# A change to a kernel

A Trainium2 kernel in raw Bass. Each change is traced through the code before it is run; then its result is given, and at the end why.

## The inputs

From the reference program:

~~~python
D_MODEL = 1024
BATCH = 1
SEQ = 128
DEPTH = 2
DEC_BATCH = 1
DEC_SEQ = 512
PAST_LEN = 128
GRID_W = 64
HEAD_DIM = 64
N_BRANCH = 4
BRANCH_DIM = D_MODEL // N_BRANCH
NA_HEADS = BRANCH_DIM // HEAD_DIM
NA_WIN_H = 8
NA_WIN_W = 16
NA_QCOLS = 16
NA_KCOLS = 32
SWA_Q_HEADS = BRANCH_DIM // HEAD_DIM
SWA_KV_HEADS = 2
SWA_WINDOW = 128
SWA_BLOCK = 128
FNET_GROUPS = 4
FNET_GROUP_DIM = BRANCH_DIM // FNET_GROUPS
DIFF_HEADS = 4
DIFF_V_DIM = BRANCH_DIM // DIFF_HEADS
DIFF_QK_DIM = DIFF_V_DIM // 2
D_FF = ((-(-8 * D_MODEL // 3)) + 255) // 256 * 256
Q_BLOCK = 128
ROPE_BASE = 10000.0
NORM_EPS = 1e-6
NEG_INF = -1e30
NA_W = NA_HEADS * HEAD_DIM
SWA_QW = SWA_Q_HEADS * HEAD_DIM
SWA_KW = SWA_KV_HEADS * HEAD_DIM
FNET_W = FNET_GROUPS * FNET_GROUP_DIM
DIFF_QKW = DIFF_HEADS * 2 * DIFF_QK_DIM
DIFF_VW = DIFF_HEADS * DIFF_V_DIM
SPLIT_SIZES = (NA_W, NA_W, NA_W, SWA_QW, SWA_KW, SWA_KW, FNET_W, DIFF_QKW, DIFF_QKW, DIFF_VW)
kernel_name = "hybrid_flow_prefix_step"
~~~

The reference program's inputs, by name, type and shape:

~~~text
x_prompt: float32 [1, 128, 1024]
x_sample: float32 [1, 512, 1024]
cache_na_kv: float32 [1, 2, 2, 128, 4, 64]
cache_swa_kv: float32 [1, 2, 2, 128, 2, 64]
cache_diff_kv: float32 [1, 2, 2, 128, 4, 64]
c: float32 [1, 1024]
c_ctx: float32 [1024]
norm1_g: float32 [2, 1024]
norm2_g: float32 [2, 1024]
ada_w: float32 [2, 1024, 6144]
ada_b: float32 [2, 6144]
w_in: float32 [2, 1024, 2304]
na_rpb: float32 [2, 4, 15, 31]
swa_sink: float32 [2, 4]
diff_lambda: float32 [2, 4, 32]
diff_subln_g: float32 [2, 64]
w_branch: float32 [2, 4, 256, 1024]
w_gate: float32 [2, 1024, 4096]
b_gate: float32 [2, 4096]
w_o: float32 [2, 1024, 1024]
w_ffn_in: float32 [2, 1024, 5632]
w_ffn_out: float32 [2, 2816, 1024]
final_norm_g: float32 [1024]
~~~

## The kernel

This version passes the check below. Parts that the changes do not touch are left out, as marked.

~~~python
from contextlib import ExitStack
import math
import numpy as np
import concourse.bass as bass
from concourse import mybir
F32 = mybir.dt.float32
F32R = mybir.dt.float32r
ALU = mybir.AluOpType
ACT = mybir.ActivationFunctionType
AX = mybir.AxisListType
P = 128
DM = 1024
KD = DM // P
NCTX, NLAT = 128, 512
T = NCTX + NLAT
TH = T // 2
TILES = T // P
L = 2
DFF = 2816
HD = 64
GRID_W = 64
PAST = 128
KEYS = NLAT + PAST
EPS = 1e-6
SC_HEAD = HD ** -0.5
SC_DIFF = 32 ** -0.5
NA_Q, SWA_Q, DIFF_Q, NA_K, DIFF_K, SWA_K = 0, 2, 4, 6, 8, 11
IN_A, IN_B = 10, 8
QK = IN_A + 2
V_NA, V_SWA, V_DIFF, FU = 0, 256, 384, 640
NBR = 4
FA, FB = 12, 10
N_GATE = KD * NBR
SLOTS = (IN_A + IN_B, N_GATE, KD, 2 * FA, KD, 2 * FB, KD)
SLOT0 = [sum(SLOTS[:i]) for i in range(8)]
CHUNKS = (IN_A + IN_B, 2 * N_GATE, KD, 2 * FA, KD, 2 * FB, KD)
D0 = [sum(CHUNKS[:i]) // 2 for i in range(8)]
UNITS = (KD, KD + 2, KD, KD, FA, KD, FB)
PER_SLOT = SLOT0[7] // 2
PER_DR = D0[7]
W_IN, GATE, W_O, FF_A, OUT_A, FF_B, OUT_B = range(7)
ADA_A, DFT, ADA_B = 16, 4, 32
PER_SM = (ADA_A + DFT + ADA_B) // 2
LOCAL = {"PER_V": 190, "PER_ATT": 64}
UNITS_T = [("na", h, 0) for h in range(4)] + [("swa", h, 0) for h in range(4)] + \
          [("df", h, c) for h in range(4) for c in range(2)]
NU, NF, NC = 16, 12, 4
WARM = {0: 7, 2: 3, 4: 4}
V_N1, V_N2, V_ADAB, V_BG, V_SINK, V_SUBG, V_LAM, V_LI, NV = 0, 8, 16, 64, 96, 100, 164, 292, 294
C_ID, C_ONE, C_RS, C_RD, C_CB, C_SB, C_C1, C_S1, NCC = [i * P for i in range(9)]
def build(nc, xT, ada, win, wgu, wo, wff, wfa, wfb, vec, cond, fgv, cst, rope, dft, bias, ckT, cvt,
          yT, okT, ovt):
    with ExitStack() as ctx:
        def sb(name, shape, dt=F32, stack=ctx):
            return stack.enter_context(nc.sbuf_tensor(name, shape, dt))
        def sem(name):
            return ctx.enter_context(nc.semaphore(name))
# ... lines 58 to 63 left out
        small = sb("small", [P, 2, KD * P])
        con = sb("con", [P, NCC])
        rp = sb("rp", [P, 4, NLAT])
        vc = sb("vc", [P, NV])
        cd = sb("cd", [P, KD, 2])
        fg = sb("fg", [P, KD])
# ... lines 70 to 77 left out
        with ExitStack() as s1:
            H = sb("H", [P, 2, KD, T], F32R, s1)
        with ExitStack() as s1:
            prob = sb("prob", [P, 4, KEYS + 1], F32, s1)
            bt = sb("bt", [P, 3, KEYS], F32, s1)
            ck = sb("ck", [P, 5, PAST], F32, s1)
            cv = sb("cv", [P, 640], F32, s1)
            otm = sb("otm", [P, TILES, 768], F32, s1)
            yf = sb("yf", [P, 2, T], F32, s1)
        ft = prob[:, :, :].rearrange("p a b -> p (a b)")[:, 0:2048].rearrange("p (c s t) -> p c s t", c=2, s=2)
        ftp = prob[:, :, :].rearrange("p a b -> p (a b)")[:, 2048:2560].rearrange("p (c s t) -> p c s t", c=2, s=2)
        sb("region1", [P, 11008])
        with ExitStack() as s1:
            qk = sb("qk", [P, QK, T], F32, s1)
            sp = sb("sp", [P, 2, KEYS + 1], F32, s1)
            pts = sb("pts", [P, 2, KEYS], F32, s1)
            tm = sb("tm", [P, TILES, IN_B * P], F32, s1)
        with ExitStack() as s1:
            BR = sb("BR", [P, 2, KD, T], F32R, s1)
            sb("pad", [P, 16], F32, s1)
            mg = sb("mg", [P, KD, T], F32, s1)
        with ExitStack() as s1:
            G = sb("G", [P, 2, FA, T], F32R, s1)
        lp = [ctx.enter_context(nc.psum_tensor(f"lp{i}", [P, 2, 512], F32)) for i in range(2)]
        ss = [ctx.enter_context(nc.psum_tensor(f"ss{i}", [P, 2, 512], F32)) for i in range(2)]
        pt = lp[0][:, :, :].rearrange("p a b -> p (a b)")
        sflat = [t[:, :, :].rearrange("p a b -> p (a b)") for t in ss]
        def halves(ap):
            return ap.rearrange("p (h t) -> p h t", h=2)
        ld_x, ld_c, ld_v = sem("ld_x"), sem("ld_c"), sem("ld_v")
        ld_w = [sem(f"ld_w{i}") for i in range(2)]
        ld_s = [sem(f"ld_s{i}") for i in range(2)]
        ld_b = [sem(f"ld_b{i}") for i in range(3)]
        ld_k = sem("ld_k")
        st_k, st_y = sem("st_k"), sem("st_y")
        w_hi = [sem(f"w_hi{i}") for i in range(2)]
        w_lo = [sem(f"w_lo{i}") for i in range(2)]
        small_used = [sem(f"small_used{i}") for i in range(2)]
        lin = [sem(f"lin{i}") for i in range(2)]
        drained = [sem(f"drained{i}") for i in range(2)]
# ... lines 118 to 136 left out
        SPLITS = (KD, KD, KD, KD, KD, FA, FB)
        SP0 = [sum(SPLITS[:i]) for i in range(8)]
        PER_SPL = SP0[7]
        PER_VF = 1 + 4 * KD
# ... lines 141 to 143 left out
            def __init__(self, eng, s):
                self.eng, self.s, self.base, self.n, self.kept = eng, s, 0, 0, []
            def mark(self, ins):
                self.n += 1
                ins.then_inc(self.s, 1)
            def wait(self):
                self.eng.wait_ge(self.s, self.base + self.n)
            def step(self, ins):
                self.mark(ins)
                self.wait()
            def enter(self, i, per):
                self.kept.append((self.base, self.n))
                self.base, self.n = self.base + self.n + i * per, 0
            def leave(self, times, per):
                assert self.n == per, (self.n, per)
                self.base, n = self.kept.pop()
                self.n = n + times * per
        def plan(seq):
            turn, combs, f = {}, [], 0
            for u, (_, (kind, _, c)) in enumerate(seq):
                if kind != "df" or c == 1:
                    turn.setdefault(u + 3, []).append((u, f))
                    f += 1
                combs.append(sum(1 for _, (k, _, c2) in seq[:u + 1] if k == "df" and c2 == 1))
            return turn, combs
        block = ctx.enter_context(nc.Block())
        @block.sync
        def _(sy):
            for started in (*w_lo, *small_used, *lin, *drained, tmw, o_out, pt_out, turned, pv_done):
                sy.sem_inc(started, 1)
            sy.dma_start(cd[:], cond).then_inc(ld_c, 16)
            sy.dma_start(con[:], cst).then_inc(ld_c, 16)
            sy.dma_start(vc[:], vec[0]).then_inc(ld_v, 16)
            sy.dma_start(x[:], xT).then_inc(ld_x, 16)
            sy.dma_start(rp[:], rope).then_inc(ld_c, 16)
            sy.dma_start(fg[:], fgv).then_inc(ld_c, 16)
            def weight(l, stage, src, j, s, skip=0):
                n = l * PER_SLOT + SLOT0[stage] // 2 + j
                sy.wait_ge(w_lo[s], 1 + n)
                sy.dma_start(wst[:, s, 0:UNITS[stage] * P], src[l, 2 * j + s + skip]).then_inc(ld_w[s], 16)
            def little(l, first, src, j, s):
                sy.wait_ge(small_used[s], 1 + l * PER_SM + first // 2 + j)
                sy.dma_start(small[:, s, :], src).then_inc(ld_s[s], 16)
            with sy.Fori(0, L) as l:
                with sy.Fori(0, ADA_A // 2) as j:
                    for s in range(2):
                        little(l, 0, ada[l, 2 * j + s], j, s)
                with sy.Fori(0, (IN_A + IN_B) // 2) as j:
                    for s in range(2):
                        weight(l, W_IN, win, j, s)
                for j in range(2):
                    for s in range(2):
                        little(l, ADA_A, dft[2 * j + s], j, s)
                sy.wait_ge(lin[1], 1 + l * PER_DR + D0[GATE])
                sy.dma_start(ck[:], ckT[l]).then_inc(ld_k, 16)
                sy.dma_start(cv[:], cvt[l]).then_inc(ld_k, 16)
                for s in range(2):
                    weight(l, GATE, wgu, 0, s)
                sy.wait_ge(tmw, 1 + (l + 1) * IN_B)
                for n, c in enumerate((NA_K, NA_K + 1, DIFF_K, DIFF_K + 1, SWA_K)):
                    sy.dma_start(okT[l, :, n], qk[:, c, 0:NCTX]).then_inc(st_k, 16)
                sy.dma_start(ovt[l], tm[:, 0, 0:640]).then_inc(st_k, 16)
                with sy.Fori(0, 4) as i:
                    for h in range(4):
                        if h < 2:
                            sy.wait_ge(s_pre, l * 5 * NU + NU + i * NU - NU + h + 3)
                        else:
                            sy.wait_ge(s_pre, l * 5 * NU + NU + i * NU + h - 1)
                        sy.dma_start(bt[:, h % 2, :], bias[l, i, h]).then_inc(ld_b[h % 2], 16)
                    sy.dma_start(bt[:, 2, :], bias[l, i, 4]).then_inc(ld_b[2], 16)
                def smalls(j):
                    for s in range(2):
                        little(l, ADA_A + DFT, ada[l, 2 * j + s + ADA_A], j, s)
                smalls(0)
                with sy.Fori(1, N_GATE // 2) as j:
                    for s in range(2):
                        weight(l, GATE, wgu, j, s)
                    smalls(j)
                for stage, src in ((W_O, wo), (FF_A, wff), (OUT_A, wfa), (FF_B, wff), (OUT_B, wfb)):
                    with sy.Fori(0, SLOTS[stage] // 2) as j:
                        for s in range(2):
                            weight(l, stage, src, j, s, 2 * FA if stage == FF_B else 0)
                sy.wait_ge(drained[1], 1 + (l + 1) * PER_DR)
                sy.wait_ge(drained[0], 1 + (l + 1) * PER_DR)
                sy.dma_start(vc[:], vec[(l + 1) % L]).then_inc(ld_v, 16)
            for k in range(KD):
                sy.wait_ge(fin, k + 1)
                sy.dma_start(yT[:, k, :], x[:, k, :]).then_inc(st_y, 16)
            sy.wait_ge(st_y, 16 * KD)
            sy.wait_ge(st_k, 16 * 6 * L)
            sy.wait_ge(ld_v, 16 * (L + 1))
        @block.gpsimd
        def _(pool):
            pool.wait_ge(ld_c, 64)
            def split_weights(l, stage, j, s):
                n = l * PER_SLOT + SLOT0[stage] // 2 + j
                w = UNITS[stage] * P
                pool.wait_ge(ld_w[s], 16 * (n + 1))
                if stage == GATE and not isinstance(j, int):
                    pool.wait_ge(lin[1], 1 + l * PER_DR + D0[GATE] + 2 * j + s - 1)
                else:
                    pool.wait_ge(lin[s], 1 + l * PER_DR + D0[stage] + j)
                pool.tensor_tensor(wr[:, s, 0, 0:w], wst[:, s, 0:w], con[:, C_ONE:C_ONE + 1].to_broadcast([P, w]), ALU.mult).then_inc(w_hi[s], 1)
                pool.wait_ge(w_hi[s], n + 1)
                pool.tensor_tensor(wr[:, s, 1, 0:w], wst[:, s, 0:w], wr[:, s, 0, 0:w].bitcast(F32),
                                   ALU.subtract).then_inc(w_lo[s], 1)
            with pool.Fori(0, L) as l:
                with pool.Fori(0, SLOTS[W_IN] // 2) as j:
                    for s in range(2):
                        split_weights(l, W_IN, j, s)
                for s in range(2):
                    split_weights(l, GATE, 0, s)
                with pool.Fori(0, 2) as i:
                    pool.wait_ge(roped, (l + 1) * 7)
                    for s in range(2):
                        pool.wait_ge(s_ready, l * 5 * NU + (2 * i + s) * NU + (1 - s))
                        pool.tensor_copy(qs[:, s, :, :], qk[:, 0:6, bass.ds(NCTX + (2 * i + s) * P, P)])\
                            .then_inc(staged, 1)
                with pool.Fori(1, SLOTS[GATE] // 2) as j:
                    for s in range(2):
                        split_weights(l, GATE, j, s)
                for stage in (W_O, FF_A, OUT_A, FF_B, OUT_B):
                    with pool.Fori(0, SLOTS[stage] // 2) as j:
                        for s in range(2):
                            split_weights(l, stage, j, s)
        @block.tensor
        def _(pe):
            def product(out, w, act, k, first, last):
                for i, (wi, ai) in enumerate(((0, 0), (0, 1), (1, 0))):
                    for h in range(2):
                        mm = pe.matmul(out[:, h, 0:TH], w[wi], act[:, ai, k, h * TH:(h + 1) * TH],
                                       start=first and i == 0, stop=last and i == 2)
                return mm
            def chunk(l, stage, j, s, act, kk, unit0=0, c=None, pair=None):
                pair = s if pair is None else pair
                pe.wait_ge(drained[pair], 1 + l * PER_DR + D0[stage] + (j if c is None else c))
                for n, k in enumerate(kk):
                    w = [wr[:, s, i, (unit0 + n) * P:(unit0 + n + 1) * P] for i in range(2)]
                    mm = product(lp[pair], w, act, k, n == 0, n == len(kk) - 1)
                mm.then_inc(lin[pair], 1)
            def weights(l, stage, j, s):
                pe.wait_ge(w_lo[s], 1 + l * PER_SLOT + SLOT0[stage] // 2 + j + 1)
            def ada_chunk(l, first, j, s, col):
                pe.wait_ge(ld_s[s], 16 * (l * PER_SM + first // 2 + j + 1))
                for k in range(KD):
                    mm = pe.matmul(ss[1][:, 0, col], small[:, s, k * P:(k + 1) * P], cd[:, k, :],
                                   start=(k == 0), stop=(k == KD - 1))
                mm.then_inc(small_used[s], 1)
            def norm_sum(n):
                pe.wait_ge(sqs, n)
                for h in range(2):
                    mm = pe.matmul(ss[0][:, h, 0:TH], ones, sqacc[:, h * TH:(h + 1) * TH], start=True, stop=True)
                mm.then_inc(nsum, 1)
            def warm(times):
                for _ in range(times):
                    pe.matmul(lp[1][:, 0, HD:512], ident, con[:, 0:512 - HD], start=True, stop=True)
            def attend(seq, u0, f0, comb0):
                turn, combs = plan(seq)
                if seq[0][0] is not None:
                    pe.wait_ge(o_out, 1 + f0)
                    warm(WARM[0])
                for u in range(len(seq) + 5):
                    if u < len(seq):
# ... lines 307 to 326 left out
                        else:
                            q = qs[p0:p0 + n, t, qc, :]
                            pe.matmul(out[:, 0:NLAT], q, qk[p0:p0 + n, kc, NCTX:T], start=True, stop=True)
                            mm = pe.matmul(out[:, NLAT:KEYS], q, ck[p0:p0 + n, cc, :], start=True, stop=True)
                        mm.then_inc(s_ready, 1)
                        if t is not None:
                            warm(WARM.get(u + 1, 0))
                    for v, f in turn.get(u - 1, ()):
# ... lines 335 to 339 left out
                        for j in js:
                            val = tm[:, 0, v0:v0 + 64] if t is None else \
                                cv[:, v0:v0 + 64] if j == 4 else tm[:, 1 + j, v0:v0 + 64]
                            mm = pe.matmul(lp[1][:, f % 2, 0:64], pts[:, f % 2, j * P:(j + 1) * P], val,
                                           start=(j == js[0]), stop=(j == 4))
                        mm.then_inc(pv_done, 1)
                    for v, f in turn.get(u, ()):
                        t, (kind, h, c) = seq[v]
                        if kind == "df":
                            pe.wait_ge(s_comb, comb0 + combs[v])
                        else:
                            pe.wait_ge(s_exp, u0 + v + 1)
                        pe.wait_ge(pt_out, 1 + f0 + f)
                        src = prob[:, v % 4, :]
                        for j in (4,) if t is None else range(5):
                            mm = pe.transpose(pt[:, j * P:(j + 1) * P], src[:, j * P:(j + 1) * P], ident)
                        mm.then_inc(t_done, 1)
            pe.wait_ge(ld_c, 64)
            pe.wait_ge(cond_ready, 1)
            with pe.Fori(0, L) as l:
                with pe.Fori(0, ADA_A // 2) as j:
                    for s in range(2):
                        ada_chunk(l, 0, j, s, bass.ds(2 * (2 * j + s), 2))
                norm_sum(l * 2 * KD + KD)
                with pe.Fori(0, IN_A // 2) as j:
                    pe.wait_ge(split, l * PER_SPL + KD)
                    for s in range(2):
                        weights(l, W_IN, j, s)
                        chunk(l, W_IN, j, s, H, range(KD))
                with pe.Fori(0, IN_B // 2) as j:
                    for s in range(2):
                        weights(l, W_IN, j + IN_A // 2, s)
                        chunk(l, W_IN, j + IN_A // 2, s, H, range(KD))
                    for s in range(2):
                        pe.wait_ge(drained[s], 1 + l * PER_DR + IN_A // 2 + j + 1)
                        pe.wait_ge(tmw, 1 + l * IN_B + 2 * j)
                        for t in range(TILES):
                            mm = pe.transpose(sflat[s][:, t * P:(t + 1) * P], qk[:, IN_A + s, t * P:(t + 1) * P], ident)
                        mm.then_inc(turned, 1)
                pe.wait_ge(tmw, 1 + (l + 1) * IN_B)
                for kc in range(4):
                    s = kc % 2
                    pe.wait_ge(ld_s[s], 16 * (l * PER_SM + ADA_A // 2 + kc // 2 + 1))
                    for c in range(2):
                        for i in range(2):
                            mm = pe.matmul(lp[c][:, i, :], tm[:, 1 + kc, FU + c * P:FU + (c + 1) * P],
                                           small[:, s, i * NLAT:(i + 1) * NLAT], start=(kc == 0), stop=(kc == 3))
                    mm.then_inc(small_used[s], 1)
                for c in range(2):
                    for i in range(2):
                        mm = pe.matmul(ss[1][:, 0, (2 * c + i) * P:(2 * c + i + 1) * P], tm[:, 0, FU + c * P:FU + (c + 1) * P],
                                       con[:, C_C1 + i * P:C_C1 + (i + 1) * P], start=True, stop=True)
                mm.then_inc(f1, 1)
                for n, c in enumerate((SWA_Q, SWA_Q + 1, SWA_K, DIFF_Q, DIFF_Q + 1, DIFF_K, DIFF_K + 1)):
                    r = C_RS if n < 3 else C_RD
# ... lines 395 to 403 left out
                for c in range(2):
                    for i in range(2):
                        mm = pe.matmul(lp[1][:, 0, c * P:(c + 1) * P], con[:, C_CB + i * P:C_CB + (i + 1) * P], ftp[:, c, i, :],
                                       start=(i == 0), stop=(i == 1))
                mm.then_inc(f3, 1)
                pe.wait_ge(f4, l + 1)
                pe.wait_ge(roped, (l + 1) * 7)
# ... lines 411 to 416 left out
                for n in range(6):
# ... lines 418 to 421 left out
                    if n >= 2:
                        pe.wait_ge(split, l * PER_SPL + SP0[S_BR] + n - 1)
                    for t in range(TILES):
                        mm = pe.transpose(sflat[n % 2][:, t * P:(t + 1) * P], otm[:, t, n * P:(n + 1) * P], ident)
                    mm.then_inc(bt_done, 1)
                def gate_pair(m, b, j, s):
                    weights(l, GATE, j, s)
                    chunk(l, GATE, j, s, H, range(KD), c=2 * j + s, pair=0)
                    chunk(l, GATE, j, s, BR, (2 * b, 2 * b + 1), unit0=KD, c=2 * j + s, pair=1)
                    ada_chunk(l, ADA_A + DFT, j, s, bass.ds(2 * (2 * j + s), 2))
                with pe.Fori(0, KD) as m:
                    pe.wait_ge(split, l * PER_SPL + SP0[S_MG])
                    for b in range(NBR):
                        gate_pair(m, b, 2 * m + b // 2, b % 2)
                with pe.Fori(0, KD // 2) as j:
                    pe.wait_ge(split, l * PER_SPL + SP0[S_H2])
                    for s in range(2):
                        weights(l, W_O, j, s)
                        chunk(l, W_O, j, s, H, range(KD))
# ... lines 441 to 454 left out
        def _(act):
            own = Own(act, a_own)
            def root(l, n, base):
                act.wait_ge(nsum, base)
                act.activation(halves(tmp[:, 2, :]), ss[0][:, :, 0:TH], ACT.Sqrt, bias=epst, scale=1.0 / DM)\
                    .then_inc(nrt, 1)
            def make_h(l, which, a_base, v_base, af_base, shift):
                for k in range(KD):
                    act.wait_ge(v_f, v_base + k + 1)
                    if k >= 2:
                        act.wait_ge(split, a_base + k - 1)
                    h = tmp[:, 2 + k % 2, :]
                    src = tmp[:, k % 2, :]
                    act.activation(h[:, 0:NCTX], src[:, 0:NCTX], ACT.Identity, bias=mod[:, shift + k, 0:1],
                                   scale=am[:, which, k, 0:1])
                    own.step(act.activation(h[:, NCTX:T], src[:, NCTX:T], ACT.Identity, bias=mod[:, shift + k, 1:2],
                                            scale=am[:, which, k, 1:2]))
                    act.activation(H[:, 0, k, :], h, ACT.Copy).then_inc(a_hi, 1)
            def exps(l, seq, u0, f0, comb0):
                turn, combs = plan(seq)
                done = {v: f for vf in turn.values() for v, f in vf}
                for u in range(len(seq) + 5):
                    for v, f in turn.get(u, ()):
                        lo = NLAT if seq[v][0] is None else 0
                        act.wait_ge(t_done, f0 + f + 1)
                        act.wait_ge(pv_done, 1 + f0 + max(f - 1, 0))
                        act.activation(pts[:, f % 2, lo:KEYS], pt[:, lo:KEYS], ACT.Copy).then_inc(pt_out, 1)
                    if u < len(seq):
                        t, (kind, h, c) = seq[u]
# ... lines 484 to 491 left out
                            act.activation(prob[:, u % 4, lo:KEYS + 1], sp[:, u % 2, lo:KEYS + 1], ACT.Exp,
                                           bias=nm[:, u % 4:u % 4 + 1], accum_out=rs[:, u % 4:u % 4 + 1]).then_inc(s_exp, 1)
                        elif kind == "na" and t is not None:
                            act.activation(prob[:, u % 4, 0:KEYS], sp[:, u % 2, 0:KEYS], ACT.Exp,
                                           bias=nm[:, u % 4:u % 4 + 1], accum_out=rs[:, u % 4:u % 4 + 1]).then_inc(s_exp, 1)
                        else:
                            act.activation(prob[:, u % 4, lo:KEYS], sflat[u % 2][:, lo:KEYS], ACT.Exp,
                                           bias=nm[:, u % 4:u % 4 + 1], scale=SC_HEAD if kind == "na" else SC_DIFF,
                                           accum_out=rs[:, u % 4:u % 4 + 1]).then_inc(s_exp, 1)
            act.wait_ge(ld_c, 64)
            act.activation(tmp[:, 2, 0:2 * KD], cd[:, :, :].rearrange("p k c -> p (k c)"), ACT.Silu).then_inc(a_own, 1)
            own.n += 1
            own.wait()
            act.activation(cd[:, :, :].rearrange("p k c -> p (k c)"), tmp[:, 2, 0:2 * KD], ACT.Copy).then_inc(cond_ready, 1)
            act.wait_ge(cond_ready, 1)
            act.wait_ge(ld_x, 16)
            for k in range(KD):
                if k >= 2:
                    act.wait_ge(sqs, k - 1)
                act.activation(tmp[:, 2 + k % 2, :], x[:, k, :], ACT.Square).then_inc(sq, 1)
            PER_A = 3 * KD
            with act.Fori(0, L) as l:
                own.enter(l, PER_A)
                act.wait_ge(ld_v, 16 * (l + 1))
                act.wait_ge(v_f, l * PER_VF + 1)
                act.activation(lam2, lam2, ACT.Exp).then_inc(a_f, 1)
                act.wait_ge(sqs, l * 2 * KD + KD)
                root(l, 0, l * 2 + 1)
                act.wait_ge(nrs, l * 2 + 1)
                act.wait_ge(mods, l * 2 + 1)
                vf = l * PER_VF + 1
                make_h(l, 0, l * PER_SPL, vf, None, 0)
                with act.Fori(0, IN_A // 2) as j:
                    for s in range(2):
                        act.wait_ge(lin[s], 1 + l * PER_DR + j + 1)
                        act.activation(halves(qk[:, 2 * j + s, :]), lp[s][:, :, 0:TH], ACT.Copy).then_inc(drained[s], 1)
                with act.Fori(0, IN_B // 2) as j:
                    for s in range(2):
                        act.wait_ge(lin[s], 1 + l * PER_DR + IN_A // 2 + j + 1)
                        act.wait_ge(turned, 1 + l * IN_B + 2 * j)
                        act.activation(halves(qk[:, IN_A + s, :]), lp[s][:, :, 0:TH], ACT.Copy).then_inc(drained[s], 1)
                act.wait_ge(f1, l + 1)
                for c in range(2):
                    act.activation(ft[:, c, :, :], lp[c][:, :, :], ACT.Copy).then_inc(f2, 1)
                act.activation(ftp.rearrange("p c s t -> p (c s t)"), ss[1][:, 0, :], ACT.Copy).then_inc(f2, 1)
                act.wait_ge(f3, l + 1)
                act.activation(yf[:, :, NCTX:T], lp[0][:, :, :], ACT.Copy, scale=(NLAT * HD) ** -0.5)
# ... lines 539 to 548 left out
                for n in range(6):
                    act.wait_ge(bt_done, l * 6 + n + 1)
                    c = n if n < 4 else n + 2
                    if n == 0:
                        act.wait_ge(pv_done, 1 + (l + 1) * 5 * NF)
                    act.activation(BR[:, 0, c, :], sflat[n % 2][:, 0:T], ACT.Copy).then_inc(a_hi, 1)
                for c in range(2):
                    act.activation(BR[:, 0, 4 + c, :], yf[:, c, :], ACT.Copy).then_inc(a_hi, 1)
                act.wait_ge(split, l * PER_SPL + SP0[S_H1B])
                make_h(l, 0, l * PER_SPL + SP0[S_H1B], vf + KD, None, 0)
                with act.Fori(0, KD) as m:
                    for b in range(NBR):
                        act.wait_ge(lin[0], 1 + l * PER_DR + D0[GATE] + 4 * m + b + 1)
                        act.wait_ge(drained[1], 1 + l * PER_DR + D0[GATE] + 4 * m + b - 1)
                        act.activation(halves(tmp[:, 2 + b % 2, :]), lp[0][:, :, 0:TH], ACT.Sigmoid,
                                       bias=vc[:, bass.ds(V_BG + 4 * m + b, 1)]).then_inc(drained[0], 1)
                act.wait_ge(lin[1], 1 + l * PER_DR + D0[W_O])
                for k in range(KD):
                    if k == 0:
                        act.wait_ge(v_f, vf + 2 * KD + KD)
                    act.activation(H[:, 0, k, :], mg[:, k, :], ACT.Copy).then_inc(a_hi, 1)
                with act.Fori(0, KD // 2) as j:
                    for s in range(2):
                        act.wait_ge(drained[s], 1 + l * PER_DR + D0[W_O] + j + 1)
                        act.wait_ge(sqs, l * 2 * KD + KD + 2 * j + s - 1)
                        act.activation(tmp[:, 2 + s, :], x[:, 2 * j + s, :], ACT.Square).then_inc(sq, 1)
# ... lines 575 to 579 left out
                for ff, out, n, f0, sg in ((FF_A, OUT_A, FA, 0, S_GA), (FF_B, OUT_B, FB, FA, S_GB)):
                    with act.Fori(0, n // 2) as j:
                        for s in range(2):
                            act.wait_ge(lin[0], 1 + l * PER_DR + D0[ff] + 2 * j + s + 1)
                            act.activation(halves(tmp[:, 2 + s, :]), lp[0][:, :, 0:TH], ACT.Silu).then_inc(drained[0], 1)
                            act.wait_ge(drained[1], 1 + l * PER_DR + D0[ff] + 2 * j + s + 1)
                            act.activation(G[:, 0, 2 * j + s, :], tmp[:, s, :], ACT.Copy).then_inc(a_hi, 1)
                    if out == OUT_B:
                        with act.Fori(0, KD // 2) as j:
                            for s in range(2):
                                act.wait_ge(drained[s], 1 + l * PER_DR + D0[OUT_B] + j + 1)
                                act.wait_ge(sqs, l * 2 * KD + 2 * KD + 2 * j + s - 1)
                                act.activation(tmp[:, 2 + s, :], x[:, 2 * j + s, :], ACT.Square).then_inc(sq, 1)
# ... lines 593 to 595 left out
        def _(ve):
            own = Own(ve, v_own)
            def rstd_of(n):
                ve.wait_ge(nrt, n)
                ve.reciprocal(rstd[:], tmp[:, 2, :])
                ve.memset(sqacc[:], 0.0).then_inc(nrs, 1)
                ve.wait_ge(nrs, n)
            def sum_square(n, k2):
                ve.wait_ge(sq, n)
                ve.tensor_tensor(sqacc[:], sqacc[:], tmp[:, 2 + k2, :], ALU.add).then_inc(sqs, 1)
                ve.wait_ge(sqs, n)
            def make_h(ah, vf, sp_):
                for k in range(KD + 1):
                    if k < KD:
                        if k >= 2:
                            ve.wait_ge(a_hi, ah + k - 1)
                        ve.tensor_tensor(tmp[:, k % 2, :], x[:, k, :], rstd[:], ALU.mult).then_inc(v_f, 1)
                    if k >= 1:
                        ve.wait_ge(a_hi, ah + k)
                        ve.tensor_tensor(H[:, 1, k - 1, :], tmp[:, 2 + (k - 1) % 2, :], H[:, 0, k - 1, :].bitcast(F32),
                                         ALU.subtract).then_inc(split, 1)
            def gains(which, scale, gain, n):
                for c in range(2):
                    m = ve.scalar_tensor_tensor(out=am[:, which, :, c], in0=mod[:, scale:scale + KD, c], scalar=1.0,
                                                in1=vc[:, gain:gain + KD], op0=ALU.add, op1=ALU.mult)
                m.then_inc(mods, 1)
                ve.wait_ge(mods, n)
            def residual(l, stage, j, s, gate):
                ve.wait_ge(lin[s], 1 + l * PER_DR + D0[stage] + j + 1)
                k = 2 * j + s
                for a, b, c in ((0, NCTX, 0), (NCTX, TH, 1), (TH, T, 1)):
                    h = a // TH
                    m = ve.scalar_tensor_tensor(out=x[:, k, a:b], in0=lp[s][:, h, a - h * TH:b - h * TH],
                                                scalar=mod[:, gate + 2 * j + s, c:c + 1], in1=x[:, k, a:b],
                                                op0=ALU.mult, op1=ALU.add)
                m.then_inc(drained[s], 1)
            def soft(l, seq, u0, f0, tile, comb0, i):
                turn, combs = plan(seq)
                for u in range(len(seq) + 5):
                    if u < len(seq):
# ... lines 636 to 639 left out
                        S = sflat[u % 2]
# ... lines 641 to 689 left out
            PER_V = LOCAL["PER_V"]
            with ve.Fori(0, L) as l:
                own.enter(l, PER_V)
                ve.wait_ge(ld_v, 16 * (l + 1))
                ah = l * PER_SPL
                vf = l * PER_VF + 1
                for i in range(2):
                    lv = vc[:, V_LAM + 64 * i:V_LAM + 64 * i + 64]
                    m = ve.tensor_tensor_reduce(out=tmp[:, i, 0:32], in0=lv[:, 0:32], in1=lv[:, 32:64], scale=1.0, scalar=0.0,
                                                op0=ALU.mult, op1=ALU.add, accum_out=lam2[:, i:i + 1])
                m.then_inc(v_f, 1)
                ve.wait_ge(a_f, l + 1)
                own.step(ve.tensor_tensor(neglam, lam2[:, 1:2], lam2[:, 0:1], ALU.subtract))
                own.step(ve.tensor_tensor(neglam, neglam, vc[:, V_LI:V_LI + 1], ALU.subtract))
                ve.wait_ge(small_used[1], 1 + l * PER_SM + ADA_A // 2)
                for c in range(2):
                    m = ve.tensor_tensor(mod[:, 0:ADA_A, c], ss[1][:, 0, c:2 * ADA_A:2], vc[:, V_ADAB:V_ADAB + ADA_A], ALU.add)
                own.step(m)
                gains(0, 8, V_N1, 2 * l + 1)
                rstd_of(2 * l + 1)
                make_h(ah, vf, None)
                with ve.Fori(0, IN_B // 2) as j:
                    for s in range(2):
                        ve.wait_ge(turned, 1 + l * IN_B + 2 * j + s + 1)
                        ve.tensor_copy(tm[:, :, bass.ds((2 * j + s) * P, P)],
                                       sflat[s][:, 0:T].rearrange("p (t c) -> p t c", t=TILES)).then_inc(tmw, 1)
                for n, c in enumerate((SWA_Q, SWA_Q + 1, SWA_K, DIFF_Q, DIFF_Q + 1, DIFF_K, DIFF_K + 1)):
                    r = 0 if n < 3 else 2
                    ve.wait_ge(rot, l * 7 + n + 1)
                    ve.wait_ge(tmw, 1 + (l + 1) * IN_B)
                    ve.tensor_tensor(tmp[:, 0, 0:NLAT], ss[n % 2][:, 1 if n % 2 else 0, :], rp[:, r + 1, :], ALU.mult)
                    own.step(ve.tensor_tensor(tmp[:, 1, 0:NLAT], qk[:, c, NCTX:T], rp[:, r, :], ALU.mult))
                    ve.tensor_tensor(qk[:, c, NCTX:T], tmp[:, 0, 0:NLAT], tmp[:, 1, 0:NLAT], ALU.add).then_inc(roped, 1)
                    ve.wait_ge(roped, l * 7 + n + 1)
                soft(l, [(None, u) for u in UNITS_T], l * 5 * NU, l * 5 * NF, 0, 0, None)
                with ve.Fori(0, 2) as i:
# ... lines 726 to 758 left out
                with ve.Fori(0, KD) as m_:
                    own.enter(m_, 2)
                    for b in range(NBR):
                        ve.wait_ge(lin[1], 1 + l * PER_DR + D0[GATE] + 4 * m_ + b + 1)
                        ve.wait_ge(drained[0], 1 + l * PER_DR + D0[GATE] + 4 * m_ + b + 1)
                        g = halves(tmp[:, 2 + b % 2, :])
                        if b == 0:
                            ve.wait_ge(v_f, vf + 2 * KD + m_)
                            m = ve.tensor_tensor(halves(tmp[:, 0, :]), lp[1][:, :, 0:TH], g, ALU.mult)
                            m.then_inc(drained[1], 1)
                        else:
                            ve.tensor_tensor(halves(tmp[:, 1, :]), lp[1][:, :, 0:TH], g, ALU.mult).then_inc(drained[1], 1)
                            ve.wait_ge(drained[1], 1 + l * PER_DR + D0[GATE] + 4 * m_ + b + 1)
                            if b < NBR - 1:
                                own.step(ve.tensor_tensor(tmp[:, 0, :], tmp[:, 0, :], tmp[:, 1, :], ALU.add))
# ... lines 774 to 776 left out
                ve.wait_ge(v_f, vf + 3 * KD)
                ve.wait_ge(small_used[1], 1 + (l + 1) * PER_SM)
                for c in range(2):
                    m = ve.tensor_tensor(mod[:, ADA_A:48, c], ss[1][:, 0, c:2 * ADA_B:2], vc[:, V_ADAB + ADA_A:V_ADAB + 48], ALU.add)
# ... lines 781 to 791 left out
                for ff, out, n, f0, sg in ((FF_A, OUT_A, FA, 0, S_GA), (FF_B, OUT_B, FB, FA, S_GB)):
                    with ve.Fori(0, n // 2) as j:
                        for s in range(2):
                            ve.wait_ge(lin[1], 1 + l * PER_DR + D0[ff] + 2 * j + s + 1)
                            ve.wait_ge(drained[0], 1 + l * PER_DR + D0[ff] + 2 * j + s + 1)
                            ve.tensor_tensor(halves(tmp[:, s, :]), lp[1][:, :, 0:TH], halves(tmp[:, 2 + s, :]), ALU.mult)\
                                .then_inc(drained[1], 1)
                            ve.wait_ge(drained[1], 1 + l * PER_DR + D0[ff] + 2 * j + s + 1)
                            ve.wait_ge(a_hi, ah + SP0[sg] + 2 * j + s + 1)
                            ve.tensor_tensor(G[:, 1, 2 * j + s, :], tmp[:, s, :], G[:, 0, 2 * j + s, :].bitcast(F32),
# ... lines 802 to 814 left out
    con = np.zeros((P, NCC), f8)
    con[:, C_ID:C_ID + P] = np.eye(P)
    con[:, C_ONE:C_ONE + P] = 1
    rope = np.zeros((P, 4, NLAT), np.float32)
# ... lines 819 to 838 left out
    dft = np.stack([np.cos(a), np.sin(a)], 1).reshape(4, P, 2 * NLAT)
    return con.astype(np.float32), rope, dft.astype(np.float32)
def biases(rpb):
    tok = np.arange(NLAT)
    r, c = tok // GRID_W, tok % GRID_W
    cs = np.clip(c - 8, 0, GRID_W - 16)
    dr = r[None, :] - r[:, None] + 7
    dc = c[None, :] - c[:, None] + 15
    valid = (c[None, :] >= cs[:, None]) & (c[None, :] < cs[:, None] + 16)
    out = np.zeros((L, 5, NLAT, KEYS), np.float32)
    out[:, :4, :, :NLAT] = np.where(valid, rpb[:, :, dr, np.clip(dc, 0, 30)], np.float32(-1e30))
    out[:, 4, :, :NLAT] = np.where(np.abs(tok[None, :] - tok[:, None]) <= 128, 0, -1e30).astype(np.float32)
    return np.ascontiguousarray(out.reshape(L, 5, 4, P, KEYS).transpose(0, 2, 1, 3, 4))
def tiles(w):
    *lead, k, m = w.shape
    w = w.reshape(*lead, k // P, P, m // P, P)
    n = len(lead)
    w = w.transpose(*range(n), n + 2, n + 1, n, n + 3)
    return np.ascontiguousarray(w.reshape(*lead, m // P, P, k))
def kernel(**inputs):
    import concourse.bacc as _bacc
    from concourse.bass_utils import run_bass_kernel_spmd as _run
    I = {k: np.asarray(v) for k, v in inputs.items()}
    f4 = np.float32
    def col(v):
        return np.swapaxes(v.reshape(*v.shape[:-1], -1, P), -1, -2)
    x = np.concatenate([I["x_prompt"][0], I["x_sample"][0]], 0)
    A = {"xT": np.ascontiguousarray(x.T.reshape(KD, P, T).transpose(1, 0, 2))}
    A["ada"] = tiles(I["ada_w"])
# ... lines 868 to 875 left out
    A["wo"] = tiles(I["w_o"])
# ... lines 877 to 879 left out
    A["wfa"] = tiles(I["w_ffn_out"][:, :FA * P])
    A["wfb"] = tiles(I["w_ffn_out"][:, FA * P:])
# ... lines 882 to 899 left out
    args = [nc.dram_tensor(n, a.shape, mybir.dt.from_np(a.dtype), kind="ExternalInput").ap() for n, a in A.items()]
    for n, shape in (("yT", (P, KD, T)), ("okT", (L, P, 5, NCTX)), ("ovt", (L, NCTX, 640))):
        args.append(nc.dram_tensor(n, shape, F32, kind="ExternalOutput").ap())
# ... lines 903 to 912 left out
~~~

## The check

Each version is built for the chip and then run in the instruction-level simulator with its race detector on. The run must end, and the outputs must be finite and agree with the reference within bounds. A version can fail by a data race, a semaphore race, a deadlock, NaN or inf, wrong values, a read of memory that it has not written, or a refusal by the build. The simulator fills memory that was never written with NaN and refuses most reads of bytes that still belong to an earlier tile.

## Change 1, to the kernel above

~~~diff
--- before.py
+++ after.py
@@ -39,8 +39,9 @@
 PER_SLOT = SLOT0[7] // 2
 PER_DR = D0[7]
 W_IN, GATE, W_O, FF_A, OUT_A, FF_B, OUT_B = range(7)
-ADA_A, DFT, ADA_B = 16, 4, 32
-PER_SM = (ADA_A + DFT + ADA_B) // 2
+ADA_A, ADA_E = 16, 8
+ADA_S, DFT, ADA_B = ADA_A - ADA_E, 4, 32
+PER_SM = (ADA_S + DFT + ADA_B) // 2
 LOCAL = {"PER_V": 190, "PER_ATT": 64}
 UNITS_T = [("na", h, 0) for h in range(4)] + [("swa", h, 0) for h in range(4)] + \
           [("df", h, c) for h in range(4) for c in range(2)]
@@ -84,6 +85,9 @@
             cv = sb("cv", [P, 640], F32, s1)
             otm = sb("otm", [P, TILES, 768], F32, s1)
             yf = sb("yf", [P, 2, T], F32, s1)
+        with ExitStack() as s1:
+            adae = sb("adae", [P, ADA_E, KD * P], F32, s1)
+            mrow = sb("mrow", [P, ADA_A * P], F32, s1)
         ft = prob[:, :, :].rearrange("p a b -> p (a b)")[:, 0:2048].rearrange("p (c s t) -> p c s t", c=2, s=2)
         ftp = prob[:, :, :].rearrange("p a b -> p (a b)")[:, 2048:2560].rearrange("p (c s t) -> p c s t", c=2, s=2)
         sb("region1", [P, 11008])
@@ -104,7 +108,8 @@
         sflat = [t[:, :, :].rearrange("p a b -> p (a b)") for t in ss]
         def halves(ap):
             return ap.rearrange("p (h t) -> p h t", h=2)
-        ld_x, ld_c, ld_v = sem("ld_x"), sem("ld_c"), sem("ld_v")
+        ld_x, ld_c, ld_v, ld_cd, ld_r, ld_a = [sem(n) for n in ("ld_x", "ld_c", "ld_v", "ld_cd", "ld_r", "ld_a")]
+        ada_rows, mrow_out, ada_turned = sem("ada_rows"), sem("mrow_out"), sem("ada_turned")
         ld_w = [sem(f"ld_w{i}") for i in range(2)]
         ld_s = [sem(f"ld_s{i}") for i in range(2)]
         ld_b = [sem(f"ld_b{i}") for i in range(3)]
@@ -171,12 +176,19 @@
         def _(sy):
             for started in (*w_lo, *small_used, *lin, *drained, tmw, o_out, pt_out, turned, pv_done):
                 sy.sem_inc(started, 1)
-            sy.dma_start(cd[:], cond).then_inc(ld_c, 16)
+            sy.dma_start(cd[:], cond).then_inc(ld_cd, 16)
+            def early(l, i):
+                sy.dma_start(adae[:, 2 * i:2 * i + 2, :], ada[l, 2 * i:2 * i + 2].rearrange("c p k -> p c k"))\
+                    .then_inc(ld_a, 16)
+            early(0, 0)
+            early(0, 1)
+            sy.dma_start(x[:], xT).then_inc(ld_x, 16)
             sy.dma_start(con[:], cst).then_inc(ld_c, 16)
             sy.dma_start(vc[:], vec[0]).then_inc(ld_v, 16)
-            sy.dma_start(x[:], xT).then_inc(ld_x, 16)
-            sy.dma_start(rp[:], rope).then_inc(ld_c, 16)
-            sy.dma_start(fg[:], fgv).then_inc(ld_c, 16)
+            early(0, 2)
+            early(0, 3)
+            sy.dma_start(rp[:], rope).then_inc(ld_r, 16)
+            sy.dma_start(fg[:], fgv).then_inc(ld_r, 16)
             def weight(l, stage, src, j, s, skip=0):
                 n = l * PER_SLOT + SLOT0[stage] // 2 + j
                 sy.wait_ge(w_lo[s], 1 + n)
@@ -185,15 +197,15 @@
                 sy.wait_ge(small_used[s], 1 + l * PER_SM + first // 2 + j)
                 sy.dma_start(small[:, s, :], src).then_inc(ld_s[s], 16)
             with sy.Fori(0, L) as l:
-                with sy.Fori(0, ADA_A // 2) as j:
-                    for s in range(2):
-                        little(l, 0, ada[l, 2 * j + s], j, s)
+                with sy.Fori(0, ADA_S // 2) as j:
+                    for s in range(2):
+                        little(l, 0, ada[l, 2 * j + s + ADA_E], j, s)
                 with sy.Fori(0, (IN_A + IN_B) // 2) as j:
                     for s in range(2):
                         weight(l, W_IN, win, j, s)
                 for j in range(2):
                     for s in range(2):
-                        little(l, ADA_A, dft[2 * j + s], j, s)
+                        little(l, ADA_S, dft[2 * j + s], j, s)
                 sy.wait_ge(lin[1], 1 + l * PER_DR + D0[GATE])
                 sy.dma_start(ck[:], ckT[l]).then_inc(ld_k, 16)
                 sy.dma_start(cv[:], cvt[l]).then_inc(ld_k, 16)
@@ -213,16 +225,23 @@
                     sy.dma_start(bt[:, 2, :], bias[l, i, 4]).then_inc(ld_b[2], 16)
                 def smalls(j):
                     for s in range(2):
-                        little(l, ADA_A + DFT, ada[l, 2 * j + s + ADA_A], j, s)
+                        little(l, ADA_S + DFT, ada[l, 2 * j + s + ADA_A], j, s)
                 smalls(0)
                 with sy.Fori(1, N_GATE // 2) as j:
                     for s in range(2):
                         weight(l, GATE, wgu, j, s)
                     smalls(j)
-                for stage, src in ((W_O, wo), (FF_A, wff), (OUT_A, wfa), (FF_B, wff), (OUT_B, wfb)):
+                for stage, src in ((W_O, wo), (FF_A, wff), (OUT_A, wfa), (FF_B, wff)):
                     with sy.Fori(0, SLOTS[stage] // 2) as j:
                         for s in range(2):
                             weight(l, stage, src, j, s, 2 * FA if stage == FF_B else 0)
+                for j in range(KD // 2):
+                    for s in range(2):
+                        weight(l, OUT_B, wfb, j, s)
+                    if j == 0:
+                        for s in range(2):
+                            sy.wait_ge(lin[s], 1 + l * PER_DR + D0[OUT_B])
+                    early((l + 1) % L, j)
                 sy.wait_ge(drained[1], 1 + (l + 1) * PER_DR)
                 sy.wait_ge(drained[0], 1 + (l + 1) * PER_DR)
                 sy.dma_start(vc[:], vec[(l + 1) % L]).then_inc(ld_v, 16)
@@ -232,9 +251,10 @@
             sy.wait_ge(st_y, 16 * KD)
             sy.wait_ge(st_k, 16 * 6 * L)
             sy.wait_ge(ld_v, 16 * (L + 1))
+            sy.wait_ge(ld_a, 16 * (L + 1) * ADA_E // 2)
         @block.gpsimd
         def _(pool):
-            pool.wait_ge(ld_c, 64)
+            pool.wait_ge(ld_c, 16)
             def split_weights(l, stage, j, s):
                 n = l * PER_SLOT + SLOT0[stage] // 2 + j
                 w = UNITS[stage] * P
@@ -290,6 +310,7 @@
                                    start=(k == 0), stop=(k == KD - 1))
                 mm.then_inc(small_used[s], 1)
             def norm_sum(n):
+                pe.wait_ge(ld_c, 16)
                 pe.wait_ge(sqs, n)
                 for h in range(2):
                     mm = pe.matmul(ss[0][:, h, 0:TH], ones, sqacc[:, h * TH:(h + 1) * TH], start=True, stop=True)
@@ -354,13 +375,30 @@
                         for j in (4,) if t is None else range(5):
                             mm = pe.transpose(pt[:, j * P:(j + 1) * P], src[:, j * P:(j + 1) * P], ident)
                         mm.then_inc(t_done, 1)
-            pe.wait_ge(ld_c, 64)
             pe.wait_ge(cond_ready, 1)
             with pe.Fori(0, L) as l:
-                with pe.Fori(0, ADA_A // 2) as j:
-                    for s in range(2):
-                        ada_chunk(l, 0, j, s, bass.ds(2 * (2 * j + s), 2))
-                norm_sum(l * 2 * KD + KD)
+                for s in range(2):
+                    pe.wait_ge(drained[s], 1 + l * PER_DR)
+                for m in range(ADA_A):
+                    if m < ADA_E:
+                        if m % 2 == 0:
+                            pe.wait_ge(ld_a, 16 * (l * ADA_E // 2 + m // 2 + 1))
+                        w = adae[:, m, :]
+                    else:
+                        pe.wait_ge(ld_s[m % 2], 16 * (l * PER_SM + (m - ADA_E) // 2 + 1))
+                        w = small[:, m % 2, :]
+                    for k in range(KD):
+                        mm = pe.matmul(lp[m // 8][0:2, m // 4 % 2, m % 4 * P:(m % 4 + 1) * P], cd[:, k, :],
+                                       w[:, k * P:(k + 1) * P], start=(k == 0), stop=(k == KD - 1))
+                    if m == ADA_E - 1:
+                        mm.then_inc(ada_rows, 1)
+                        norm_sum(l * 2 * KD + KD)
+                    elif m >= ADA_E:
+                        mm.then_inc(small_used[m % 2], 1)
+                pe.wait_ge(mrow_out, 2 * (l + 1))
+                for m in range(ADA_A):
+                    mm = pe.transpose(ss[1][:, 0, 2 * m:2 * m + 2], mrow[0:2, m * P:(m + 1) * P], con[0:2, C_ID:C_ID + 2])
+                mm.then_inc(ada_turned, 1)
                 with pe.Fori(0, IN_A // 2) as j:
                     pe.wait_ge(split, l * PER_SPL + KD)
                     for s in range(2):
@@ -379,7 +417,7 @@
                 pe.wait_ge(tmw, 1 + (l + 1) * IN_B)
                 for kc in range(4):
                     s = kc % 2
-                    pe.wait_ge(ld_s[s], 16 * (l * PER_SM + ADA_A // 2 + kc // 2 + 1))
+                    pe.wait_ge(ld_s[s], 16 * (l * PER_SM + ADA_S // 2 + kc // 2 + 1))
                     for c in range(2):
                         for i in range(2):
                             mm = pe.matmul(lp[c][:, i, :], tm[:, 1 + kc, FU + c * P:FU + (c + 1) * P],
@@ -428,7 +466,7 @@
                     weights(l, GATE, j, s)
                     chunk(l, GATE, j, s, H, range(KD), c=2 * j + s, pair=0)
                     chunk(l, GATE, j, s, BR, (2 * b, 2 * b + 1), unit0=KD, c=2 * j + s, pair=1)
-                    ada_chunk(l, ADA_A + DFT, j, s, bass.ds(2 * (2 * j + s), 2))
+                    ada_chunk(l, ADA_S + DFT, j, s, bass.ds(2 * (2 * j + s), 2))
                 with pe.Fori(0, KD) as m:
                     pe.wait_ge(split, l * PER_SPL + SP0[S_MG])
                     for b in range(NBR):
@@ -498,7 +536,7 @@
                             act.activation(prob[:, u % 4, lo:KEYS], sflat[u % 2][:, lo:KEYS], ACT.Exp,
                                            bias=nm[:, u % 4:u % 4 + 1], scale=SC_HEAD if kind == "na" else SC_DIFF,
                                            accum_out=rs[:, u % 4:u % 4 + 1]).then_inc(s_exp, 1)
-            act.wait_ge(ld_c, 64)
+            act.wait_ge(ld_cd, 16)
             act.activation(tmp[:, 2, 0:2 * KD], cd[:, :, :].rearrange("p k c -> p (k c)"), ACT.Silu).then_inc(a_own, 1)
             own.n += 1
             own.wait()
@@ -515,8 +553,14 @@
                 act.wait_ge(ld_v, 16 * (l + 1))
                 act.wait_ge(v_f, l * PER_VF + 1)
                 act.activation(lam2, lam2, ACT.Exp).then_inc(a_f, 1)
+                act.wait_ge(ada_rows, l + 1)
+                act.activation(mrow[0:2, 0:ADA_A * P // 2], lp[0][0:2, :, :].rearrange("p a b -> p (a b)"), ACT.Copy)\
+                    .then_inc(mrow_out, 1)
                 act.wait_ge(sqs, l * 2 * KD + KD)
                 root(l, 0, l * 2 + 1)
+                act.wait_ge(small_used[1], 1 + l * PER_SM + ADA_S // 2)
+                act.activation(mrow[0:2, ADA_A * P // 2:ADA_A * P], lp[1][0:2, :, :].rearrange("p a b -> p (a b)"), ACT.Copy)\
+                    .then_inc(mrow_out, 1)
                 act.wait_ge(nrs, l * 2 + 1)
                 act.wait_ge(mods, l * 2 + 1)
                 vf = l * PER_VF + 1
@@ -701,7 +745,7 @@
                 ve.wait_ge(a_f, l + 1)
                 own.step(ve.tensor_tensor(neglam, lam2[:, 1:2], lam2[:, 0:1], ALU.subtract))
                 own.step(ve.tensor_tensor(neglam, neglam, vc[:, V_LI:V_LI + 1], ALU.subtract))
-                ve.wait_ge(small_used[1], 1 + l * PER_SM + ADA_A // 2)
+                ve.wait_ge(ada_turned, l + 1)
                 for c in range(2):
                     m = ve.tensor_tensor(mod[:, 0:ADA_A, c], ss[1][:, 0, c:2 * ADA_A:2], vc[:, V_ADAB:V_ADAB + ADA_A], ALU.add)
                 own.step(m)
@@ -713,6 +757,7 @@
                         ve.wait_ge(turned, 1 + l * IN_B + 2 * j + s + 1)
                         ve.tensor_copy(tm[:, :, bass.ds((2 * j + s) * P, P)],
                                        sflat[s][:, 0:T].rearrange("p (t c) -> p t c", t=TILES)).then_inc(tmw, 1)
+                ve.wait_ge(ld_r, 32)
                 for n, c in enumerate((SWA_Q, SWA_Q + 1, SWA_K, DIFF_Q, DIFF_Q + 1, DIFF_K, DIFF_K + 1)):
                     r = 0 if n < 3 else 2
                     ve.wait_ge(rot, l * 7 + n + 1)
~~~

### Trace

1. Hunks in order.
- Constants: `ADA_E = 8`, `ADA_S = 8`, `PER_SM = (8+4+32)//2 = 22`.
- Buffers: `adae` (8·1024 fp32) and `mrow` (16·128 fp32) join the stacked region below `region1`.
- Semaphores: `ld_cd`, `ld_r`, `ld_a`, `ada_rows`, `mrow_out`, `ada_turned` are new.
- Sync start: `cd` goes on `ld_cd`, `rp` and `fg` on `ld_r`, `con` alone on `ld_c`; four `early(0, i)` loads go on `ld_a`.
- Sync loop: `little` bases are renumbered, `OUT_B` is unrolled, and `early((l+1) % L, j)` sits inside it. A final `ld_a` wait is added.
- Pool: waits `ld_c` 16.
- PE: `norm_sum` waits `ld_c`; ada rows are formed in `lp[0:2]`, then transposed from `mrow` into `ss[1]`; DFT and gate indices shift.
- ACT: waits `ld_cd` and adds two PSUM copies into `mrow`.
- DVE: waits `ada_turned` and `ld_r`.

2. Space. `H` is 2·8·640·4 = 40960 bytes. The second group is 10256+7680+2560+2560+15360+5120 = 43536. The new group is 32768+8192 = 40960. `region1` holds 11008·4 = 44032, so the group adds nothing to the total. `adae` lies on `H` bytes 0..32768 and `mrow` on 32768..40960.

3. Do `adae` and `mrow` get overwritten by `H` before PE finishes with them? `H` is written in `make_h`, after ACT's `act.wait_ge(mods, l * 2 + 1)` and, on DVE, after `gains`. Both follow `ve.wait_ge(ada_turned, l + 1)`, which the last transpose raises after all reads of `adae` and `mrow`. PE runs matmuls in program order, so that increment covers them. Closed.

4. Does the reload in layer 0 hit a live `H`? FF_B matmuls read `H`; `OUT_B` reads `G`. Before `early`, sync waits `lin[s]` ≥ 1 + 75l + D0[OUT_B], with D0 = (18+64+8+24+8+20)//2 = 71. FF_B gives 10 increments per pair, and 71 is reached only when both pairs of the last FF_B chunk are done. The older writers of `H` reach PE through `split`. The OUT_B weights of j=0 are issued before this wait, and FF_B does not need them, so there is no cycle either.

5. Little-load counts. Slot s sees 4 ada loads, 2 DFT, 16 later ones: 22 = `PER_SM`. PE at m=8 waits `ld_s[0]` ≥ 16(22l+1), at m=15 `ld_s[1]` ≥ 16(22l+4). DFT waits 16(22l+4+kc//2+1); the gate's first wait is 16(22l+6+1), last 16(22l+22). `small_used` bases are 0, 4 and 6. They agree.

6. Ada matmul shapes. lhsT `cd[:, k, :]` is [128,2], rhs is [128,128], and the output is [2,128] in `lp[m//8]`, bank `m//4%2`, columns `m%4*128`. Four groups share a bank, but each is finished before the next `start`. The Trainium skill's PSUM page says `first_mm` clears bits, not data, so the earlier rows survive. The transpose uses `mrow[0:2]`, a 2×2 identity and a [128,2] output, which puts chunk m at columns 2m and 2m+1, exactly what DVE reads with step 2.

7. PSUM reuse and collisions. PE waits `drained[s]` ≥ 1+75l for both pairs before the first row. `ada_rows` follows m=7; ACT then copies `lp[0]` while PE writes `ss[0]` and `lp[1]`, all other banks. The second copy waits `small_used[1]` ≥ 1+22l+4, which is m=15. PE waits `mrow_out` ≥ 2(l+1) before the transposes, so W_IN's writes of `lp` come after both copies. No collision appears.

8. Deadlock among PE, ACT and DVE? PE reaches m=7 needing only `drained`, `ld_a` and `cond_ready`. `norm_sum` needs `sqs`, whose squares ACT issued before this layer. ACT's root needs `nsum`, then m=15, then the copy; `ada_turned` releases DVE, whose `rstd_of` takes `nrt`, already raised. There is no cycle on the printed lines. Whether an omitted DVE line still awaits `ld_c` at 64 cannot be judged; the verdict does not use it.

9. Removed `ld_c` 64 waits. `con` is first read by PE in `norm_sum`, after the new wait; Pool has its own. DVE reads `rp` after `ld_r` 32, which is the sum of both DMAs on it. `fg`'s reader is in omitted lines; on DVE it follows the same wait.

10. `ld_a`. The four loads at the start each do `.then_inc(ld_a, 16)`, issued with nothing waiting between them:
`early(0, 0)`, `early(0, 1)`, then x, con, vc, then `early(0, 2)`, `early(0, 3)`. PE waits
`pe.wait_ge(ld_a, 16 * (l * ADA_E // 2 + m // 2 + 1))`.
At l=0 that is 16 at m=0, 32 at m=2, 48 at m=4, 64 at m=6. Is 16 a proof that `adae[:, 0:2, :]` landed? Each load has 128 partitions, so it runs on 16 engines, each giving +1. With loads 0 and 1 both in flight, 15 increments of load 0 and one of load 1 also make 16, while one engine's eight partitions of load 0 are still unwritten. The Trainium skill's DMA page says exactly this: with two DMAs in flight on one semaphore, a wait for 16·(k+1) can pass before DMA k has landed, and one semaphore per in-flight slot is needed.

11. Does any line order load 1 after load 0? Between the two calls there is no `wait_ge`; same-queue issue does not order completion, by the same page. PE's only other gates are `cond_ready` and `drained`, neither tied to `ld_a`. Only the wait for 64 covers every outstanding increment. In layer 1 the thresholds are 80, 96, 112, 128, and the OUT_B weight waits pace the issues.

12. Contrast with the other load semaphores. `ld_w`, `ld_s` and `ld_b` are per slot, with each reload waiting for the previous consumer; `ld_k` and the new `ld_r` have several loads, and the printed `ld_r` wait is for the sum. `ld_a` alone has intermediate thresholds met by increments of several outstanding DMAs. The final sync wait is 16·3·8//2 = 192, twelve loads of 16, correct.

13. Weighing. Overlay, counts, PSUM use and waiting order all close. The first PE wait of the kernel, `ld_a` ≥ 16, can be met by increments of different DMAs. It is expected to be reported first, as a race on the semaphore; the unordered read of `adae` is its consequence. The remaining chance of a pass rests on a detector that treats loads of one queue as completing in order.

Verdict before the run: it fails with a semaphore race (chance of passing: 30 in 100).

### Result

The version failed with a semaphore race.

~~~text
SemaphoreRace: PE (I-918) waits for semaphore $105 ld_a >= 16, which can be met by SP (I-66) (incremented it to 16) and also by SP (I-72) (incremented it to 64): on hardware the wait may pass after either.
~~~

## Trying a fix

Steps 10 and 11 found it: `ld_a >= 16` is the PE wait at `m == 0`, and SP's increments to 16 and to 64 come from unordered `early` loads. A repair needs one semaphore per `adae` pair, counted by layer; one wait for 64 would give up the staged start.

~~~diff
--- before.py
+++ after.py
@@ -109,5 +109,6 @@
         def halves(ap):
             return ap.rearrange("p (h t) -> p h t", h=2)
-        ld_x, ld_c, ld_v, ld_cd, ld_r, ld_a = [sem(n) for n in ("ld_x", "ld_c", "ld_v", "ld_cd", "ld_r", "ld_a")]
+        ld_x, ld_c, ld_v, ld_cd, ld_r = [sem(n) for n in ("ld_x", "ld_c", "ld_v", "ld_cd", "ld_r")]
+        ld_a = [sem(f"ld_a{i}") for i in range(ADA_E // 2)]
         ada_rows, mrow_out, ada_turned = sem("ada_rows"), sem("mrow_out"), sem("ada_turned")
         ld_w = [sem(f"ld_w{i}") for i in range(2)]
@@ -180,5 +181,5 @@
             def early(l, i):
                 sy.dma_start(adae[:, 2 * i:2 * i + 2, :], ada[l, 2 * i:2 * i + 2].rearrange("c p k -> p c k"))\
-                    .then_inc(ld_a, 16)
+                    .then_inc(ld_a[i], 16)
             early(0, 0)
             early(0, 1)
@@ -252,5 +253,6 @@
             sy.wait_ge(st_k, 16 * 6 * L)
             sy.wait_ge(ld_v, 16 * (L + 1))
-            sy.wait_ge(ld_a, 16 * (L + 1) * ADA_E // 2)
+            for loaded in ld_a:
+                sy.wait_ge(loaded, 16 * (L + 1))
         @block.gpsimd
         def _(pool):
@@ -383,5 +385,5 @@
                     if m < ADA_E:
                         if m % 2 == 0:
-                            pe.wait_ge(ld_a, 16 * (l * ADA_E // 2 + m // 2 + 1))
+                            pe.wait_ge(ld_a[m // 2], 16 * (l + 1))
                         w = adae[:, m, :]
                     else:
~~~

Each semaphore now has one load outstanding. Its next load is issued after sync waits for `lin` at `D0[OUT_B]`, which PE reaches only after its `ld_a[m // 2]` wait. The thresholds are 16 and 32, and sync ends at 48. Three more semaphores are the new cost. The remaining risk is a second fault hidden so far, chiefly in left-out DVE lines that may still rely on `ld_c`. Chance of passing: 77 in 100.

The patched version passed the check.

The run confirms that one semaphore per `adae` pair removes the reported race, and that the doubt about left-out DVE lines relying on `ld_c` brought no failure; the patched version was not run on a chip. The patch cures the fault. It adds no order between the loads and keeps the staged waits, at the cost of three more semaphores. No other printed load semaphore needs mending.

## Why change 1 failed

The rule comes from the Trainium skill's DMA page: when DMAs in flight share a semaphore, an intermediate count does not show which has landed. Before the change the ada loads went through `little`, with one semaphore per slot and a reload held by `small_used`, and `ld_c` was waited for only at 64, the sum of its loads. On a chip the failing version could give wrong values: PE could multiply bytes that are not yet the weights (not run).

The trace in hindsight. Steps 10 and 11 decided it.

Step 13 is false in "The first PE wait of the kernel, `ld_a` ≥ 16": PE first waits `cond_ready` and then `drained` for both pairs. The wait is the first on `ld_a` only.

Recounted and right: 40960, 43536 and 44032 bytes, `PER_SM` 22, D0[OUT_B] 71, thresholds 80 to 128 in layer 1, and 192 for twelve loads.

The result settles step 13's doubt about a detector that takes one queue's loads as completing in order. Step 9 on `fg` and step 8 on an omitted `ld_c` wait rested on left-out lines; the patched version passed with those lines as they are, so no wait there holds out for `ld_c` at 64. No second fault showed.

To carry over. When a change prefetches several DMAs ahead and waits for them one at a time, check that each has its own semaphore, or that the wait is for the sum of all in flight on the shared one.
